# A change to a kernel

A Trainium2 kernel in raw Bass. Each change is traced through the code before it is run; then its result is given, and at the end why.

## The inputs

From the reference program:

~~~python
D_MODEL = 1024
BATCH = 1
SEQ = 256
DEPTH = 1
ATT_HEADS = 8
HEAD_DIM = 64
ATT_WIDTH = ATT_HEADS * HEAD_DIM
MOBA_BLOCK = 256
MOBA_TOPK = 3
MOBA_QCHUNK = 32
REL_BUCKETS = 32
REL_MAX_DIST = 128
SSM_WIDTH = D_MODEL // 2
SSM_GROUP = 16
SSM_GROUPS = SSM_WIDTH // SSM_GROUP
SSM_STATE = 64
DT_MIN = 1e-3
DT_MAX = 1e-1
N_BRANCH = 2
IN_WIDTH = 3 * ATT_WIDTH + SSM_WIDTH + N_BRANCH * D_MODEL
N_EXPERTS = 32
TOP_K = 4
D_FF = D_MODEL
SWIGLU_ALPHA = 1.702
SWIGLU_LIMIT = 7.0
MOE_BLOCK = 256
RMS_EPS = 1e-6
N_MOD = 6
kernel_name = "hybrid_s5_moba_moe_adaln_block"
_drawn_inputs = setup_inputs
def setup_inputs(seed: int = 0) -> dict:
    key = jax.random.key(seed)
    ks = iter(jax.random.split(key, 32))
    f32 = jnp.float32
    L, D, G, P, C = DEPTH, D_MODEL, SSM_GROUPS, SSM_STATE, SSM_GROUP
    def nrm(shape, scale):
        return jax.random.normal(next(ks), shape, f32) * scale
    return {
        "x": nrm((BATCH, SEQ, D), 1.0),
        "c": nrm((BATCH, D), 1.0),
        "rel_bias": nrm((REL_BUCKETS, ATT_HEADS), 0.5),
        "w_ada": nrm((L, D, N_MOD * D), 0.5 * D ** -0.5),
        "b_ada": nrm((L, N_MOD * D), 0.02),
        "g_pre_mix": 1.0 + nrm((L, D), 0.05),
        "g_post_mix": 1.0 + nrm((L, D), 0.05),
        "g_pre_ffn": 1.0 + nrm((L, D), 0.05),
        "g_post_ffn": 1.0 + nrm((L, D), 0.05),
        "w_in": nrm((L, D, IN_WIDTH), D ** -0.5),
        "ssm_a_re": -0.5 + nrm((L, G, P), 0.01),
        "ssm_a_im": math.pi * jnp.arange(P, dtype=f32)[None, None, :] + nrm((L, G, P), 0.01),
        "ssm_log_dt": jax.random.uniform(next(ks), (L, G), f32,
                                         minval=math.log(DT_MIN), maxval=math.log(DT_MAX)),
        "ssm_b_re": nrm((L, G, P, C), (2 * C) ** -0.5),
        "ssm_b_im": nrm((L, G, P, C), (2 * C) ** -0.5),
        "ssm_c_re": nrm((L, G, C, P), (2 * P) ** -0.5 * 4.0),
        "ssm_c_im": nrm((L, G, C, P), (2 * P) ** -0.5 * 4.0),
        "ssm_d": nrm((L, SSM_WIDTH), 1.0),
        "w_glu": nrm((L, SSM_WIDTH, 2 * SSM_WIDTH), SSM_WIDTH ** -0.5),
        "w_ssm_out": nrm((L, SSM_WIDTH, D), SSM_WIDTH ** -0.5),
        "w_att_out": nrm((L, ATT_WIDTH, D), ATT_WIDTH ** -0.5),
        "w_out": nrm((L, D, D), D ** -0.5),
        "w_router": nrm((L, D, N_EXPERTS), D ** -0.5),
        "b_router": nrm((L, N_EXPERTS), 0.01),
        "w_exp_in": nrm((L, N_EXPERTS, D, 2 * D_FF), D ** -0.5),
        "b_exp_in": nrm((L, N_EXPERTS, 2 * D_FF), 0.01),
        "w_exp_out": nrm((L, N_EXPERTS, D_FF, D), D_FF ** -0.5),
        "b_exp_out": nrm((L, N_EXPERTS, D), 0.01),
    }
def setup_inputs(seed=0):
    import zlib
    import numpy as np
    out = dict(_drawn_inputs(seed))
    spreads = {}
    factors = {'g_post_ffn': 4.236,
     'ssm_a_re': 6.972,
     'b_router': 4.014,
     'b_exp_in': 8.0,
     'b_exp_out': 8.0}
    for name, (base, spread) in spreads.items():
        noise = np.random.default_rng([zlib.crc32(name.encode()), seed]).standard_normal(out[name].shape)
        drawn = base * np.exp(spread * noise) if base else spread * noise
        out[name] = __import__('jax').numpy.asarray(drawn.astype(out[name].dtype))
    for name, factor in factors.items():
        out[name] = (out[name] * factor).astype(out[name].dtype)
    return out
~~~

## The kernel

This version passes the check below. Parts that the changes do not touch are left out, as marked.

~~~python
from contextlib import ExitStack
import math
import numpy as np
import concourse.bass as bass
from concourse import mybir
F32 = mybir.dt.float32
F32R = mybir.dt.float32r
I32 = mybir.dt.int32
U32 = mybir.dt.uint32
ALU = mybir.AluOpType
ACT = mybir.ActivationFunctionType
AX = mybir.AxisListType.X
P = 128
D = 1024
T = 256
TT = T // P
KD = D // P
HEADS, HD = 8, 64
# ... lines 19 to 21 left out
GROUPS, GC, GP = 32, 16, 64
ST = GROUPS * GP // P
BUCKETS, MAX_DIST = 32, 128
NE, TOPK, FF = 32, 4, 1024
CAP = P
LIMIT, ALPHA = 7.0, 1.702
EPS = 1e-6
MASKED = -1.0e30
NOWHERE = 1000.0
GELU_C = math.sqrt(2.0 / math.pi)
ROUND = 12582912.0
C_ID, C_ONE, C_TRI, C_IOTA = 0, P, 2 * P, 3 * P
C_EVEN = 4 * P
C_ODD = C_EVEN + 1
# ... lines 36 to 45 stand in the diff
HALVES = 12
HW = 2048
# ... lines 48 to 56 left out
    elif name not in ADA and name[:2] != "wo":
# ... lines 58 to 62 left out
def emptied(f):
    who = FILLS[f][2]
    return who, sum(x[2] == who for x in FILLS[:f + 1])
# ... lines 66 to 84 left out
class Steps:
    def __init__(self, eng, sem):
        self.eng, self.sem, self.n, self.at = eng, sem, 0, 0
    def do(self, ins):
        ins.then_inc(self.sem, 1)
        self.n += 1
    def settle(self):
        self.eng.wait_ge(self.sem, self.at + self.n)
def build(nc, x, c, rel_bias, w_ada, b_ada, g_pre_mix, g_post_mix, g_pre_ffn, g_post_ffn, w_in,
# ... lines 94 to 97 left out
    with ctx:
        def sb(name, shape, dt=F32):
            return ctx.enter_context(nc.sbuf_tensor(name, shape, dt))
        def sem(name):
            return ctx.enter_context(nc.semaphore(name))
        cst = sb("cst", [P, C_HOT])
        xs = sb("xs", [P, TT, D])
# ... lines 105 to 117 left out
        h2_hi, h2_lo = sb("h2_hi", [P, TT, D], F32R), sb("h2_lo", [P, TT, D], F32R)
        b1_hl = sb("b1_hl", [2 * NE, 2 * FF], F32R)
# ... lines 120 to 133 left out
        bank = [psum[:, i, :] for i in range(8)]
        bu_re, bu_im = psum[:, 0:2, 0:T], psum[:, 0:2, T:2 * T]
        at = [0]
        def carve(n, where=None):
            start = at[0] if where is None else where
            if where is None:
                at[0] += n
                assert at[0] <= 19712
            return work[:, start:start + n]
        ident = cst[:, C_ID:C_ID + P]
        ones = cst[:, C_ONE:C_ONE + P]
# ... lines 145 to 165 left out
        attn_flat = carve(2304)
# ... lines 167 to 169 left out
        turn_tmp = attn_flat[:, 1536:2048]
        btct = carve(2048)
# ... lines 172 to 178 stand in the diff
        b_bar = qk_flat[:, 512:1536].rearrange("p (r s c) -> p r s c", r=2, s=ST)
        b_tmp = qk_flat[:, 1536:1792].rearrange("p (s c) -> p s c", s=ST)
# ... lines 181 to 191 left out
        junk = ssm_flat[:, 2304:3328]
        hot = ssm_flat[0:BUCKETS + 1, 1600:1600 + N_HOT]
        gv = ssm_flat[:, 0:1024]
        gt_ = ssm_flat[:, 1024:2048]
# ... lines 196 to 198 left out
        acc = hT[:, :, :].rearrange("p k t -> p (k t)").rearrange("p (a n) -> p a n", a=TT)
# ... lines 200 to 211 left out
        b1_raw = tail[0:2 * NE, 0:2 * FF]
        b2all = tail[0:NE, 2 * FF:2 * FF + D]
        h2 = hT[:, :, :].rearrange("p k t -> p (k t)").rearrange("p (a n) -> p a n", a=TT)
# ... lines 215 to 220 left out
        ldt, cond_c, dcol = vcol[:, 0:16], vcol[:, 16:24], vcol[:, 24:28]
        are, aim = vcol[:, 28:44], vcol[:, 44:60]
        ss = little(2)
        ms = little(2)
        rstd = little(2)
# ... lines 226 to 241 left out
        slot_in = [sem(f"slot_in{s}") for s in range(MIX_SLOTS)]
        raw_in = [sem(f"raw_in{s}") for s in range(SLOTS)]
        lo_ready = [sem(f"lo_ready{s}") for s in range(SLOTS)]
        hi_ready, w_used = sem("hi_ready"), sem("w_used")
# ... lines 246 to 249 left out
        ada_summed, ada_done, ada_emptied, scaled = sem("ada_summed"), sem("ada_done"), sem("ada_emptied"), sem("scaled")
# ... lines 251 to 253 left out
        moe_in = sem("moe_in")
        fill_done, dve_emptied, act_emptied = sem("fill_done"), sem("dve_emptied"), sem("act_emptied")
        emptied_sem = {"dve": dve_emptied, "act": act_emptied}
        v_step, a_step, g_step = sem("v_step"), sem("a_step"), sem("g_step")
        relb_ready, vrow_ready = sem("relb_ready"), sem("vrow_ready")
        vrow_turned, vcol_ready, cond_ready = sem("vrow_turned"), sem("vcol_ready"), sem("cond_ready")
# ... lines 260 to 262 left out
        squares, rstd_ready, normed = sem("squares"), sem("rstd_ready"), sem("normed")
        h_turned, hT_ready, rT_ready = sem("h_turned"), sem("hT_ready"), sem("rT_ready")
        bu_done, bu_read, x_ready, y_done = sem("bu_done"), sem("bu_read"), sem("x_ready"), sem("y_done")
        y_read = sem("y_read")
        s_done, logits_ready, exp_done, probs_ready, p_turned, pT_ready = (
            sem("s_done"), sem("logits_ready"), sem("exp_done"), sem("probs_ready"), sem("p_turned"), sem("pT_ready"))
# ... lines 269 to 275 stand in the diff
        sel_ready, pick_ready, pick_t_ready = sem("sel_ready"), sem("pick_ready"), sem("pick_t_ready")
        h2_hi_ready, h2_ready, b1_hi_ready, b1_ready = sem("h2_hi_ready"), sem("h2_ready"), sem("b1_hi_ready"), sem("b1_ready")
# ... lines 278 to 296 left out
        def slot(s, k):
            return ring[:, s, :].rearrange("p (k n) -> p k n", k=k)
        block = ctx.enter_context(nc.Block())
        @block.sync
        def _(sp):
# ... lines 302 to 316 left out
            sp.dma_start(vrow[16:24, :], c.rearrange("o (k p) -> (o k) p", p=P)).then_inc(vec_in, 16)
            sp.dma_start(vrow[24:28, :], ssm_d.rearrange("o (k p) -> (o k) p", p=P)).then_inc(vec_in, 16)
            sp.dma_start(vrow[28:44, :], ssm_a_re[0].rearrange("(s a) p -> s (a p)", a=2)).then_inc(vec_in, 16)
            sp.dma_start(vrow[44:60, :], ssm_a_im[0].rearrange("(s a) p -> s (a p)", a=2)).then_inc(vec_in, 16)
            sp.dma_start(ldt_in, ssm_log_dt[0].rearrange("(s a) -> s a", a=2)).then_inc(vec_in, 16)
            sp.dma_start(cst[:, :], const[:, 0:C_HOT]).then_inc(const_in, 16)
            for a in range(TT):
                sp.dma_start(xs[:, a, :], x[0, a * P:(a + 1) * P, :]).then_inc(x_in, 16)
            for n, name in enumerate(MIX):
                s = n % MIX_SLOTS
                if n == MIX_SLOTS:
                    sp.wait_ge(bline_ready, 1)
                    sp.dma_start(bias_line, bline).then_inc(bias_out, 16)
                    sp.wait_ge(bias_out, 16)
                    sp.dma_start(bias_rows[:, :, 0:N_HOT],
                                 bias_line.rearrange("h (o n) -> h o n", o=1).broadcast_to([HEADS, P, N_HOT])
                                 ).then_inc(bias_out, 16)
# ... lines 334 to 340 stand in the diff
                sp.dma_start(slot(s, k), src.rearrange("(k p) n -> p k n", p=P)).then_inc(slot_in[s], 16)
            def load(e, hs):
                sp.dma_start(w_raw[:, hs % SLOTS, :].rearrange("p (k n) -> p k n", k=4 if hs < 8 else 2),
                             moe_source(e, hs)).then_inc(raw_in[hs % SLOTS], 16)
            def stream(i0, i1, e0):
                with sp.Fori(i0, i1 - 1) as i:
                    for hs in range(SLOTS, HALVES + SLOTS):
                        sp.wait_ge(lo_ready[hs % SLOTS], i * USES + hs // SLOTS)
                        load(i - e0 if hs < HALVES else i - e0 + 1, hs % HALVES)
                for hs in range(SLOTS, HALVES):
                    sp.wait_ge(lo_ready[hs % SLOTS], (i1 - 1) * USES + hs // SLOTS)
                    load(i1 - 1 - e0, hs)
            sp.wait_ge(x_ready, 8)
# ... lines 354 to 356 left out
            sp.wait_ge(route_ready, 1)
            more = sp.value_load(flag[0:1, 0:1], min_val=0, max_val=1)
            with sp.If(more > 0):
                for hs in range(SLOTS):
                    sp.wait_ge(lo_ready[hs], NE * USES)
                    load(0, hs)
                stream(NE, 2 * NE, NE)
            for a in range(TT):
                sp.wait_ge(out_ready, a + 1)
                sp.dma_start(out[0, a * P:(a + 1) * P, :], xs[:, a, :]).then_inc(stored, 16)
            sp.wait_ge(stored, 16 * TT)
        @block.gpsimd
        def _(pool):
            G = Steps(pool, g_step)
            gtt = pool.tensor_tensor
            def gchain(ins):
                G.do(ins)
                G.settle()
            gchain(pool.memset(relb, MASKED))
# ... lines 376 to 387 stand in the diff
            G.do(pool.tensor_copy(e_re, ec))
            gchain(pool.tensor_copy(e_im, es))
            def unit():
                G.do(gtt(n1, e_re, e_re, ALU.mult))
                gchain(gtt(n2, e_im, e_im, ALU.mult))
# ... lines 393 to 431 left out
            for n in range(8):
# ... lines 433 to 443 left out
                gtt(xi3, xi3, t3, ALU.add).then_inc(x_ready, 1)
                pool.wait_ge(x_ready, n + 1)
            pool.dma_start(row_g2, broadcast(g_post_ffn, 0, D)).then_inc(g_post_in, 16)
            bias_matrix(2)
            pool.wait_ge(y_done, 8)
            for r in range(2):
                pool.dma_start(b1_raw[r * NE:(r + 1) * NE, :], b_exp_in[0]).then_inc(moe_in, 16)
            for h in range(3, HEADS):
                bias_matrix(h)
            pool.wait_ge(ada_done, len(ADA))
            pool.dma_start(b2all, b_exp_out[0]).then_inc(moe_in, 16)
            pool.wait_ge(att_ready, 4)
            pool.dma_start(wr, w_router[0].rearrange("(k p) e -> p k e", p=P)).then_inc(moe_in, 16)
            pool.dma_start(br[:, :], b_router).then_inc(moe_in, 16)
            pool.wait_ge(merged_ready, 4)
            for a in range(TT):
                pool.dma_start(xs[:, a, :], x[0, a * P:(a + 1) * P, :]).then_inc(x_again, 16)
# ... lines 461 to 469 stand in the diff
                    pool.tensor_tensor(w_lo[:, POOL_SLOT, :], w_raw[:, POOL_SLOT, :], w_hi[:, POOL_SLOT, :].bitcast(F32),
                                       ALU.subtract).then_inc(lo_ready[POOL_SLOT], 1)
# ... lines 472 to 475 left out
            with pool.If(more > 0):
# ... lines 477 to 483 stand in the diff
            def arrive(name):
                n = MIX.index(name)
                pe.wait_ge(slot_in[n % MIX_SLOTS], 16 * (n // MIX_SLOTS + 1))
# ... lines 487 to 497 left out
            pe.wait_ge(hot_in, 16)
# ... lines 499 to 509 stand in the diff
                out_b = free_bank(f)
                w = slot(s, k_n)
# ... lines 512 to 573 left out
            def states_to_outputs(n):
                pe.wait_ge(x_ready, n + 1)
                j = n // 2
                if n % 2 == 0 and j >= 1:
                    pe.wait_ge(y_read, j)
# ... lines 579 to 588 left out
            for n, (name, b) in enumerate(seq):
# ... lines 590 to 593 left out
                    tokens(name, b, hT)
                else:
# ... lines 596 to 603 stand in the diff
                if h == 0:
                    pe.wait_ge(act_emptied, emptied(FILL[("v", 1)])[1])
                r = 64 * (h % 2)
                o = bank[6 + h % 2]
                for a in range(TT):
                    mm = pe.matmul(o[:, a * P:a * P + (a + 1) * P], qT[r:r + 64, h // 2, a * P:(a + 1) * P],
                                   kT[r:r + 64, h // 2, 0:(a + 1) * P], start=True, stop=True,
# ... lines 611 to 618 stand in the diff
                    if h % 2 == 0:
                        arrive(name)
# ... lines 621 to 632 left out
                mm.then_inc(p_turned, 1)
                pe.wait_ge(pT_ready, h + 1)
# ... lines 635 to 651 stand in the diff
                features("ao", b, 4, attT)
            pe.wait_ge(glu_ready, 1)
            arrive("so")
            for b in range(4):
                features("so", b, 4, gluT)
# ... lines 657 to 662 left out
            def turn_h2(a):
                pe.wait_ge(normed, TT + a + 1)
# ... lines 665 to 671 left out
            def logits(a):
# ... lines 673 to 675 left out
                pe.matmul(bank[a][:, 0:NE], ones[0:1, :], br[:, :], start=False, stop=True).then_inc(logit_done, 1)
            pe.wait_ge(ada_emptied, len(ADA))
# ... lines 678 to 782 left out
            def combine_last(i):
                pe.wait_ge(xe_ready, i + 2)
# ... lines 785 to 791 stand in the diff
            pe.wait_ge(b1_ready, 1)
            with pe.Fori(0, NE) as i:
# ... lines 794 to 802 left out
        def _(act):
# ... lines 804 to 812 left out
            act.activation(m4[:, 0:8], cond_c, ACT.Tanh, scale=0.5).then_inc(dt_ready, 1)
# ... lines 814 to 830 left out
            for r in range(2):
                if r == 0:
                    act.wait_ge(bc_turned, 1)
                act.activation(BT[:, r, :, :].rearrange("p j s -> p (j s)"), bank[r][:, :], ACT.Copy).then_inc(
# ... lines 835 to 837 left out
            for r in range(2):
                act.activation(CT[:, r, :, :].rearrange("p j s -> p (j s)"), bank[2 + r][:, :], ACT.Copy).then_inc(
                    *((a_step, 1) if r == 0 else (bc_ready, 1)))
            st.n += 1
            for g in range(4):
                act.wait_ge(h_turned, g + 1)
                act.activation(hT[:, 2 * g:2 * g + 2, :].rearrange("p k t -> p (k t)"), bank[6 + g % 2][:, :],
                               ACT.Copy).then_inc(hT_ready, 1)
            def empty(name, b, dst, func=ACT.Copy, scale=1.0):
                f = FILL[(name, b)]
                act.wait_ge(fill_done, f + 1)
                act.activation(dst, bank[4 + f % 2][:, :], func, scale=scale).then_inc(act_emptied, 1)
# ... lines 850 to 857 left out
            for b in range(2):
# ... lines 859 to 866 stand in the diff
                act.activation(lo[:, 0:P], lo[:, 0:P], ACT.Exp, bias=mx[:, 0:1], accum_out=sums[:, 0:1]).then_inc(exp_done, 1)
                act.activation(lo[:, P:3 * P], lo[:, P:3 * P], ACT.Exp, bias=mx[:, 1:2], accum_out=sums[:, 1:2]).then_inc(exp_done, 1)
                if h < 6:
                    name = ("ga1", "gs0", "gs1")[h // 2]
                    dst = two(ga_t, 2 + h) if h < 2 else two(gs_t, h - 2)
                    empty(name, h % 2, dst, ACT.Tanh, 0.5)
                else:
                    if h == 6:
                        act.wait_ge(gelu_out, 1)
                    for b in range(2):
                        if h == 6:
                            empty("glu", b, gv[:, 512 * b:512 * b + 512])
                        else:
                            empty("glu", 2 + b, gt_[:, 512 * b:512 * b + 512], ACT.Tanh, 0.25)
                act.wait_ge(p_turned, h + 1)
# ... lines 882 to 893 stand in the diff
                    act.wait_ge(fill_done, f + 1)
                    sq = act.activation(junk[:, 512 * n:512 * n + 512], bank[4 + f % 2], ACT.Square,
                                        accum_out=ss_y[:, 2 * a + n:2 * a + n + 1])
# ... lines 897 to 923 stand in the diff
                act.activation(w_hi[:, hs % SLOTS, :], w_raw[:, hs % SLOTS, :], ACT.Copy).then_inc(hi_ready, 1)
            def rows_in(i, part, done, n_done):
                act.wait_ge(done, i + 1)
                for n in range(2):
                    last = act.activation(part[:, 4 * n:4 * n + 4, :].rearrange("p k s -> p (k s)"), bank[6 + n], ACT.Copy)
                last.then_inc(n_done, 1)
            def gate_tanh(i, half):
                act.wait_ge(g_ready, 2 * i + (half + 1))
                act.activation(th_c, g_c, ACT.Tanh, scale=ALPHA / 2).then_inc(gate_th, 1)
# ... lines 933 to 936 left out
            def picks_in(i):
                act.wait_ge(pick_turned, i + 2)
                act.activation(two_gates, bank[2][:, T:T + 2], ACT.Copy, accum_out=gate_s)
                act.activation(pickT[:, :], bank[2][:, 0:T], ACT.Copy).then_inc(pickT_ready, 1)
# ... lines 941 to 966 left out
            def expert_last(i):
# ... lines 968 to 974 stand in the diff
                expert(i, True)
# ... lines 976 to 981 left out
                    expert_last(i)
# ... lines 983 to 989 stand in the diff
            tt, ts, stt = dve.tensor_tensor, dve.tensor_scalar, dve.scalar_tensor_tensor
            def chain(ins):
                V.do(ins)
                V.settle()
# ... lines 994 to 998 left out
            dve.wait_ge(vcol_ready, 1)
# ... lines 1000 to 1005 stand in the diff
            chain(ts(m1, theta, 1.0 / (2 * math.pi), ROUND, ALU.mult, ALU.add))
            chain(ts(m1, m1, -ROUND, None, ALU.add))
# ... lines 1008 to 1011 left out
            ts(theta, theta, 3.1415925, -3.1415925, ALU.min, ALU.max).then_inc(theta_ready, 1)
            dve.wait_ge(sine_ready, 3)
            chain(tt(ec, ec, ec, ALU.mult))
            ts(ec, ec, -2.0, 1.0, ALU.mult, ALU.add).then_inc(trig_ready, 1)
# ... lines 1016 to 1037 left out
            for r, (a, b, op) in enumerate(((0, 1, ALU.subtract), (1, 0, ALU.add))):
                V.do(tt(b_tmp, b_in[:, a, :, :], over_c(zre), ALU.mult))
                chain(tt(b_tmp2, b_in[:, b, :, :], over_c(zim), ALU.mult))
                for g in range(2):
                    rows = slice(64 * g, 64 * g + 64)
                    last = tt(b_bar[rows, r, :, GC * g:GC * g + GC], b_tmp[rows], b_tmp2[rows], op)
                    if r == 0 or g == 0:
                        chain(last)
            last.then_inc(bc_padded, 1)
            for r in range(2):
                for g in range(2):
                    last = ts(c_pad[:, r, :, 64 * g:64 * g + 64], c_in[:, r, :, :], cst[:, C_EVEN + g:C_EVEN + g + 1],
                              1.0 if r == 0 else -1.0, ALU.mult, ALU.mult)
            last.then_inc(bc_padded, 1)
            def sum_ada(n):
                name = ADA[n]
                m = MIX.index(name)
                acc_n = ada_acc[:, n % 2, :]
                w = slot(m % MIX_SLOTS, 8)
                dve.wait_ge(slot_in[m % MIX_SLOTS], 16 * (m // MIX_SLOTS + 1))
# ... lines 1058 to 1064 stand in the diff
                rows, r = len(ADA), ADA_ROW[name]
                stt(acc_n[0:rows], b_rows, ident[0:rows, r:r + 1], acc_n[0:rows], ALU.mult, ALU.add).then_inc(ada_summed, 1)
            def empty_ada(n):
                name = ADA[n]
                src = bank[ADA_BANK[n]]
                dve.wait_ge(ada_done, n + 1)
                v = slice(512 * (name[3] == "b"), 512 * (name[3] == "b") + 512)
                if name[:2] == "sh":
                    dve.tensor_copy(row_b[:, v], src).then_inc(ada_emptied, 1)
                    return
                row, g_in = {"sc1": (row_a, g_pre_in), "gt1": (row_g, g_mix_in), "sc2": (row_a, g_ffn_in),
                             "gt2": (row_g2, g_post_in)}[name[:3]]
                dve.wait_ge(g_in, 16)
                stt(row[:, v], src, 1.0 if name[:2] == "sc" else 0.0, row[:, v], ALU.add, ALU.mult).then_inc(ada_emptied, 1)
# ... lines 1079 to 1083 left out
            dve.wait_ge(rstd_ready, 2)
            dve.wait_ge(ada_emptied, 2)
            for a in range(TT):
                last = stt(xs[:, a, :], xs[:, a, :], rstd[:, a:a + 1], row_a[:, :], ALU.mult, ALU.mult)
            last.then_inc(scaled, 1)
            dve.wait_ge(scaled, 1)
# ... lines 1090 to 1110 left out
            def skip(j):
                dve.wait_ge(y_done, 2 * j + 2)
                stt(uT[:, j, :], uT[:, j, :], dcol[:, j:j + 1], bank[2][:, 0:T],
                    ALU.mult, ALU.add).then_inc(y_read, 1)
            tp3 = by_tile(tp)
            for n in range(8):
# ... lines 1117 to 1132 left out
                for m in range(2):
                    decay = rho[:, 2 * n + m:2 * n + m + 1].broadcast_to([P, T])
                    for z in (zr, zi):
                        v = z[:, m * T:(m + 1) * T]
                        last = dve.tensor_tensor_scan(v, decay, v, 0.0, ALU.mult, ALU.add)
                        if m == 0 or z is zr:
# ... lines 1139 to 1154 stand in the diff
                if h >= 2:
                    dve.wait_ge(p_turned, h - 1)
                lo = lg_m[h % 2]
                stt(lo, bank[6 + h % 2][:, 0:3 * P], HD ** -0.5, bias_m[h % 2], ALU.mult, ALU.add).then_inc(logits_ready, 1)
                dve.wait_ge(logits_ready, h + 1)
                V.do(dve.reduce_max(m1[:, 0:1], lo[:, 0:P], AX))
                chain(dve.reduce_max(m1[:, 1:2], lo[:, P:3 * P], AX))
                ts(mx, m1[:, 0:2], -1.0, None, ALU.mult).then_inc(max_ready, 1)
                dve.wait_ge(exp_done, 2 * h + 2)
                chain(dve.reciprocal(m2[:, 0:2], sums))
# ... lines 1165 to 1176 stand in the diff
            dve.wait_ge(act_emptied, emptied(FILL[("glu", 3)])[1])
            stt(gv, gt_, 1.0, gv, ALU.add, ALU.mult).then_inc(glu_ready, 1)
            dve.wait_ge(act_emptied, emptied(FILL[("ao", 3)])[1])
            chain(stt(ao_flat, ta_flat, 1.0, ao_flat, ALU.add, ALU.mult))
            for b in range(4):
                f = FILL[("so", b)]
                v = slice(512 * b, 512 * b + 512)
                dve.wait_ge(fill_done, f + 1)
                stt(gs_flat[:, v], gs_flat[:, v], 1.0, bank[4 + f % 2][:, :], ALU.add, ALU.mult).then_inc(dve_emptied, 1)
# ... lines 1186 to 1201 stand in the diff
                chain(dve.max(top[:, a, :], lgr[:, a, :]))
                V.do(dve.max_index(idx[:, a, :], top[:, a, :], lgr[:, a, :]))
                ts(ms2[:, a:a + 1], top[:, a, 0:1], -1.0, None, ALU.mult).then_inc(top_ready, 1)
            dve.wait_ge(top_ready, 2)
            V.settle()
# ... lines 1207 to 1209 left out
            for a in range(TT):
                chain(ts(topx[:, a, 0:TOPK], topx[:, a, 0:TOPK], m2[:, a:a + 1], None, ALU.mult))
                for j in range(TOPK):
                    key = idf[:, a, j:j + 1]
                    if j == 0:
                        chain(ts(msk[:, a, :], iota[:, 0:NE], key, None, ALU.is_equal))
                        chain(ts(gat[:, a, :], iota[:, 0:NE], key, topx[:, a, 0:1], ALU.is_equal, ALU.mult))
                    else:
                        chain(stt(msk[:, a, :], iota[:, 0:NE], key, msk[:, a, :], ALU.is_equal, ALU.add))
# ... lines 1219 to 1231 stand in the diff
                V.do(ts(pick_t[:, a, :], ones, 0.0, None, ALU.mult))
            V.do(dve.tensor_copy(ident_r[:, :], ident))
            V.do(tt(sel_table, ident[0:2 * NE, 0:NE + 1], ident[0:2 * NE, NE:2 * NE + 1], ALU.add))
            V.settle()
# ... lines 1236 to 1244 left out
            V.settle()
            for a in range(TT):
                for h in range(2):
                    V.do(tt(gate_hl[:, a, h * NE:(h + 1) * NE, 1], gat[:, a, :],
                            gate_hl[:, a, h * NE:(h + 1) * NE, 0].bitcast(F32), ALU.subtract))
# ... lines 1250 to 1262 stand in the diff
                   ).then_inc(lo_ready[hs % SLOTS], 1)
            def one_hots(dst, i, ready):
                for a in range(TT):
                    last = ts(dst[:, a, :], iota, row_of[:, a, bass.ds(i, 1)], None, ALU.is_equal)
                last.then_inc(ready, 1)
            def clamp(i, half):
                dve.wait_ge(up_done, 4 * i + (2 * half + 2))
                ts(g_c, bank[2 * half][:, :], LIMIT, None, ALU.min).then_inc(g_ready, 1)
# ... lines 1271 to 1275 left out
            def swish(i, half):
                dve.wait_ge(gate_th, 2 * i + (half + 1))
                V.settle()
                stt(act_t[:, 512 * half:512 * half + 512], th_c, 1.0, u_c, ALU.add, ALU.mult).then_inc(act_ready, 1)
            def act_low(i, half):
# ... lines 1281 to 1283 left out
                tt(v, bank[half], hi.bitcast(F32), ALU.subtract).then_inc(aT_ready, 1)
            def out_low(i):
                for n in range(2):
                    v = slice(512 * n, 512 * n + 512)
                    dve.wait_ge(y_hi_ready, 2 * i + (n + 3))
                    last = stt(y_lo[:, v], bank[4 + n], gate_s, y_hi[:, v].bitcast(F32), ALU.mult, ALU.subtract)
# ... lines 1290 to 1328 left out
            def expert_last(i):
                out_low(i)
# ... lines 1331 to 1336 stand in the diff
            expert_last(NE - 1)
# ... lines 1338 to 1343 left out
            dve.drain()
# ... lines 1345 to 1352 stand in the diff
        "w_ssm_out", "w_att_out", "w_out", "w_router", "b_router", "w_exp_in", "b_exp_in", "w_exp_out", "b_exp_out"]
# ... lines 1354 to 1370 left out
~~~

## The check

Each version is built for the chip and then run in the instruction-level simulator with its race detector on. The run must end, and the outputs must be finite and agree with the reference within bounds. A version can fail by a data race, a semaphore race, a deadlock, NaN or inf, wrong values, a read of memory that it has not written, or a refusal by the build. The simulator fills memory that was never written with NaN and refuses most reads of bytes that still belong to an earlier tile.

## Change 1, to the kernel above

~~~diff
--- before.py
+++ after.py
@@ -36,10 +36,12 @@
 C_HOT = C_ODD + 1
 N_HOT = 2 * T - 1
 C_N = C_HOT + N_HOT
-MIX = ["sc1a", "sc1b", "sh1a", "sh1b", "u", "q", "gt1a", "k", "gt1b", "v", "sh2a", "ga0", "sh2b", "ga1",
-       "sc2a", "gs0", "sc2b", "gt2a", "gs1", "gt2b", "glu", "ao", "so", "wo0", "wo1"]
+MIX = ["sc1a", "sc1b", "sh1a", "sh1b", "u", "gt1a", "q", "gt1b", "k", "sh2a", "v", "sh2b", "ga0", "ga1",
+       "sc2a", "gs0", "sc2b", "gs1", "gt2a", "glu", "gt2b", "ao", "so", "wo0", "wo1"]
 ADA = ["sc1a", "sc1b", "sh1a", "sh1b", "gt1a", "gt1b", "sh2a", "sh2b", "sc2a", "sc2b", "gt2a", "gt2b"]
-ADA_BANK = [4, 5, 4, 5, 3, 3, 3, 0, 1, 0, 1, 0]
+ADA_BANK = [4, 5, 4, 5, 3, 3, 3, 3, 0, 1, 0, 1]
+SPLIT_ADA = 4
+ADA_HEAD = {0: 8, 1: 9, 3: 10, 5: 11}
 ADA_ROW = {n: 2 * ["sh1", "sc1", "gt1", "sh2", "sc2", "gt2"].index(n[:3]) + (n[3] == "b") for n in ADA}
 MIX_SLOTS = 4
 PW = 4096
@@ -172,7 +174,7 @@
         BT = btct[:, 0:1024].rearrange("p (r j s) -> p r j s", r=2, j=4)
         CT = btct[:, 1024:2048].rearrange("p (r j s) -> p r j s", r=2, j=4)
         row_g2 = btct[:, 0:1024]
-        carve(1024)
+        cond_b = carve(1024)[:, 0:512].rearrange("p (k m) -> p k m", k=KD // 2)
         ada_acc = carve(1024).rearrange("p (b n) -> p b n", b=2)
         b_rows = carve(512)[0:len(ADA), :]
         b_in = qk_flat[:, 0:512].rearrange("p (r s c) -> p r s c", r=2, s=ST)
@@ -269,7 +271,7 @@
         pv_done, att_ready, max_ready = sem("pv_done"), sem("att_ready"), sem("max_ready")
         gelu_in, gelu_th, gelu_out = sem("gelu_in"), sem("gelu_th"), sem("gelu_out")
         glu_ready, merged_ready = sem("glu_ready"), sem("merged_ready")
-        x1_ready = sem("x1_ready")
+        x1_ready, x1_squares = sem("x1_ready"), sem("x1_squares")
         logit_done, top_ready, topexp, mask_ready, rank_done, route_ready = (
             sem("logit_done"), sem("top_ready"), sem("topexp"), sem("mask_ready"), sem("rank_done"), sem("route_ready"))
         gates_turned, gT_ready, b2_done, acc_init = sem("gates_turned"), sem("gT_ready"), sem("b2_done"), sem("acc_init")
@@ -334,7 +336,8 @@
                 if n >= MIX_SLOTS:
                     before = MIX[n - MIX_SLOTS]
                     if before in ADA:
-                        sp.wait_ge(ada_summed, ADA.index(before) + 1)
+                        m = ADA.index(before)
+                        sp.wait_ge(ada_done if m < SPLIT_ADA else ada_summed, m + 1)
                     else:
                         sp.wait_ge(fill_done, used_up(n - MIX_SLOTS))
                 src, k = source(name)
@@ -376,12 +379,12 @@
             pool.dma_start(relb[0:BUCKETS, :], rel_bias).then_inc(relb_ready, 16)
             gchain(pool.memset(nhalf, -0.5))
             pool.dma_start(row_g[:, :], broadcast(g_post_mix, 0, D)).then_inc(g_mix_in, 16)
-            def root(n, bias, slot_n):
-                pool.wait_ge(squares, slot_n + 1)
+            def root(n, bias):
                 gchain(pool.tensor_scalar(ms[:, n:n + 1], ss[:, n:n + 1], 1.0 / D, bias, ALU.mult, ALU.add))
                 gtt(rstd[:, n:n + 1], ms[:, n:n + 1], nhalf[:, 0:1], ALU.pow).then_inc(rstd_ready, 1)
             for n in range(TT):
-                root(n, EPS, n)
+                pool.wait_ge(squares, n + 1)
+                root(n, EPS)
             G.do(pool.memset(tab_c[:, :, 0:1], 1.0))
             G.do(pool.memset(tab_s[:, :, 0:1], 0.0))
             pool.wait_ge(trig_ready, 1)
@@ -461,9 +464,12 @@
             for n in range(TT):
                 pool.wait_ge(squares, TT + n + 1)
                 gchain(gtt(ss[:, n:n + 1], ss_y[:, 2 * n:2 * n + 1], ss_y[:, 2 * n + 1:2 * n + 2], ALU.add))
-                root(n, 4.0 * EPS, TT + n)
-            for n in range(TT):
-                root(n, EPS, 2 * TT + n)
+                root(n, 4.0 * EPS)
+                pool.wait_ge(x1_squares, n + 1)
+                root(n, EPS)
+            pool.wait_ge(b1_hi_ready, 1)
+            low = slice(NE, 2 * NE)
+            gtt(b1_hl[low, :], b1_raw[low, :], b1_hl[low, :].bitcast(F32), ALU.subtract).then_inc(b1_ready, 1)
             def low_parts(i):
                 for hs in range(POOL_SLOT, HALVES, SLOTS):
                     pool.wait_ge(hi_ready, i * HALVES + (hs + 1))
@@ -477,7 +483,8 @@
                 with pool.Fori(NE, 2 * NE) as i:
                     low_parts(i)
             for n in range(TT):
-                root(n, EPS, 6 + n)
+                pool.wait_ge(squares, 2 * TT + n + 1)
+                root(n, EPS)
         @block.tensor
         def _(pe):
             seen = {s: 0 for s in range(MIX_SLOTS)}
@@ -499,11 +506,19 @@
             pe.matmul(bank[6][0:HEADS, 0:N_HOT], relb, hot,
                       start=True, stop=True).then_inc(bline_done, 1)
             def ada(n):
-                pe.wait_ge(ada_summed, n + 1)
                 before = [m for m in range(n) if ADA_BANK[m] == ADA_BANK[n]]
                 if before:
                     pe.wait_ge(ada_emptied, before[-1] + 1)
-                pe.matmul(bank[ADA_BANK[n]], ones, ada_acc[:, n % 2, :], start=True, stop=True).then_inc(ada_done, 1)
+                if n < SPLIT_ADA:
+                    if n == 0:
+                        pe.wait_ge(cond_ready, 1)
+                    m = MIX.index(ADA[n])
+                    pe.wait_ge(slot_in[m], 16)
+                    w = slot(m, 8)
+                    for k in range(KD // 2):
+                        pe.matmul(bank[ADA_BANK[n]], cond_b[:, k, :], w[:, KD // 2 + k, :], start=k == 0, stop=False)
+                pe.wait_ge(ada_summed, n + 1)
+                pe.matmul(bank[ADA_BANK[n]], ones, ada_acc[:, n % 2, :], start=n >= SPLIT_ADA, stop=True).then_inc(ada_done, 1)
             def features(name, b, k_n, rhs):
                 s = MIX.index(name) % MIX_SLOTS
                 f = FILL[(name, b)]
@@ -596,8 +611,8 @@
                     features(name, b, 8, hT)
                 if n >= 1:
                     states_to_outputs(n - 1)
-                if n in (2, 4, 6):
-                    ada(3 + n // 2)
+                if n % 2:
+                    ada(4 + n // 2)
             def scores(h):
                 if h >= 2:
                     pe.wait_ge(pT_ready, h - 1)
@@ -611,8 +626,9 @@
                                    tile_position=(r, 0))
                 mm.then_inc(s_done, 1)
             scores(0)
+            scores(1)
             for h in range(HEADS):
-                if h < HEADS - 1:
+                if 0 < h < HEADS - 1:
                     scores(h + 1)
                 if h < 6:
                     name = ("ga1", "gs0", "gs1")[h // 2]
@@ -635,17 +651,17 @@
                 if h % 2 == 0 and h >= 2:
                     pe.wait_ge(att_ready, h // 2)
                 if h == 0:
-                    pe.wait_ge(ada_emptied, 7)
+                    pe.wait_ge(ada_emptied, 8)
                 r = 64 * (h % 2)
                 o = bank[3][r:r + 64, 0:T]
                 pe.matmul(o, vv[:, 0, h * HD:(h + 1) * HD], pt_m[h % 2][:, 0:T], start=True, stop=False,
                           tile_position=(0, r))
                 pe.matmul(o[:, P:T], vv[:, 1, h * HD:(h + 1) * HD], pt_m[h % 2][:, T:3 * P],
                           start=False, stop=True, tile_position=(0, r)).then_inc(pv_done, 1)
-                if h < 5:
+                if h in ADA_HEAD:
                     if h == 0:
                         pe.wait_ge(bu_read, 8)
-                    ada(7 + h)
+                    ada(ADA_HEAD[h])
             pe.wait_ge(att_ready, 4)
             arrive("ao")
             for b in range(4):
@@ -785,7 +801,7 @@
                 combine(i)
             pe.wait_ge(gT_ready, 1)
             turn_picks(-1, 0)
-            pe.wait_ge(acc_init, 1)
+            pe.wait_ge(acc_init, 2)
             pe.wait_ge(h2_ready, 1)
             gather(0, h2_hi, gather_hi)
             gather(0, h2_lo, gather_lo)
@@ -859,8 +875,6 @@
                 empty("v", b, vv[:, b, :])
             for b in range(2):
                 empty("ga0", b, two(ga_t, b), ACT.Tanh, 0.5)
-            act.wait_ge(gelu_in, 1)
-            act.activation(gt_, gt_, ACT.Tanh, scale=GELU_C).then_inc(gelu_th, 1)
             for h in range(HEADS):
                 act.wait_ge(max_ready, h + 1)
                 lo = lg_m[h % 2]
@@ -882,12 +896,19 @@
                 if h >= 2:
                     act.wait_ge(pv_done, h - 1)
                 act.activation(pt_m[h % 2], bank[6 + h % 2][:, 0:3 * P], ACT.Copy).then_inc(pT_ready, 1)
+                if h == 0:
+                    act.wait_ge(gelu_in, 1)
+                    act.activation(gt_, gt_, ACT.Tanh, scale=GELU_C).then_inc(gelu_th, 1)
                 if h % 2 == 1:
                     act.wait_ge(pv_done, h + 1)
                     j = h // 2
                     act.activation(attT[:, j, :], bank[3][:, 0:T], ACT.Copy).then_inc(att_ready, 1)
             for b in range(4):
                 empty("ao", b, two(aoT, b))
+            def square_x1(n):
+                act.wait_ge(x1_ready, n + 1)
+                act.activation(junk, xs[:, n, :], ACT.Square, accum_out=ss[:, n:n + 1]).then_inc(x1_squares, 1)
+                act.wait_ge(x1_squares, n + 1)
             for a in range(TT):
                 for n in range(2):
                     f = FILL[(f"wo{n}", a)]
@@ -897,27 +918,31 @@
                     if n:
                         sq.then_inc(squares, 1)
                     empty(f"wo{n}", a, y_sb[:, a, 512 * n:512 * n + 512])
-                act.wait_ge(squares, TT + a + 1)
-            for n in range(TT):
-                act.wait_ge(x1_ready, n + 1)
-                act.activation(junk, xs[:, n, :], ACT.Square, accum_out=ss[:, n:n + 1]).then_inc(squares, 1)
-                act.wait_ge(squares, 2 * TT + n + 1)
+                    if a == 1 and n == 0:
+                        act.wait_ge(act_emptied, emptied(f)[1])
+                        square_x1(0)
+            act.wait_ge(squares, TT + 2)
+            square_x1(1)
             for a in range(TT):
                 for n in range(2):
                     act.wait_ge(h_turned, 4 + 2 * a + n + 1)
                     act.activation(rT[:, 4 * n:4 * n + 4, a * P:(a + 1) * P],
                                    bank[6 + n].rearrange("p (k t) -> p k t", k=4), ACT.Copy).then_inc(rT_ready, 1)
+            act.wait_ge(normed, 2 * TT)
+            act.activation(h2_hi[:, :, :], h2, ACT.Copy).then_inc(h2_hi_ready, 1)
+            act.wait_ge(moe_in, 80)
+            act.wait_ge(logit_done, 2)
+            act.activation(b1_hl[:, :], b1_raw, ACT.Copy).then_inc(b1_hi_ready, 1)
             for a in range(TT):
                 act.wait_ge(top_ready, a + 1)
                 act.activation(topx[:, a, 0:TOPK], top[:, a, 0:TOPK], ACT.Exp, bias=ms2[:, a:a + 1],
                                accum_out=sums[:, a:a + 1]).then_inc(topexp, 1)
             act.wait_ge(gates_turned, 1)
             act.activation(gT[:, :], bank[2][0:NE, 0:T], ACT.Copy).then_inc(gT_ready, 1)
-            act.wait_ge(normed, 2 * TT)
-            act.activation(h2_hi[:, :, :], h2, ACT.Copy).then_inc(h2_hi_ready, 1)
-            act.wait_ge(moe_in, 80)
-            act.wait_ge(logit_done, 2)
-            act.activation(b1_hl[:, :], b1_raw, ACT.Copy).then_inc(b1_hi_ready, 1)
+            act.wait_ge(h2_ready, 1)
+            act.wait_ge(b2_done, 1)
+            for q in (2, 3, 0, 1):
+                act.activation(acc[:, q // 2, 512 * (q % 2):512 * (q % 2) + 512], bank[4 + q], ACT.Copy).then_inc(acc_init, 1)
             def high(i, hs):
                 act.wait_ge(raw_in[hs % SLOTS], i * (16 * USES) + (16 * (hs // SLOTS) + 16))
                 act.wait_ge(w_used, i * HALVES + (hs + 1))
@@ -968,7 +993,6 @@
                 picks_in(i)
                 out_high(i)
                 rows_in(i + 1, xe_lo, gather_lo, xe_ready)
-            act.wait_ge(acc_init, 1)
             act.sem_inc(w_used, SLOTS)
             rows_in(0, xe_hi, gather_hi, xe_hi_ready)
             with act.Fori(0, NE) as i:
@@ -983,7 +1007,7 @@
             act.wait_ge(normed, 3 * TT)
             for n in range(TT):
                 act.activation(act_t, acc[:, n, :], ACT.Square, accum_out=ss[:, n:n + 1]).then_inc(squares, 1)
-                act.wait_ge(squares, 3 * TT + n + 1)
+                act.wait_ge(squares, 2 * TT + n + 1)
         @block.vector
         def _(dve):
             V = Steps(dve, v_step)
@@ -1000,6 +1024,9 @@
             dve.wait_ge(dt_ready, 2)
             chain(stt(cond_c, m4[:, 0:8], 1.0, cond_c, ALU.add, ALU.mult))
             chain(ts(cond_c, cond_c, 0.5, None, ALU.mult))
+            for k in range(KD // 2):
+                last = ts(cond_b[:, k, :], ones, cond_c[:, KD // 2 + k:KD // 2 + k + 1], None, ALU.mult)
+            last.then_inc(cond_ready, 1)
             V.do(ts(lam, are, -1e-4, None, ALU.min))
             chain(tt(theta, aim, ldt, ALU.mult))
             tt(rho, lam, ldt, ALU.mult).then_inc(theta_ready, 1)
@@ -1058,7 +1085,7 @@
                 if n >= 2:
                     dve.wait_ge(ada_done, n - 1)
                 chain(ts(acc_n, w[:, 0, :], cond_c[:, 0:1], None, ALU.mult))
-                for k in range(1, KD):
+                for k in range(1, KD // 2 if n < SPLIT_ADA else KD):
                     chain(stt(acc_n, w[:, k, :], cond_c[:, k:k + 1], acc_n, ALU.mult, ALU.add))
                 if n == 0:
                     dve.wait_ge(b_rows_in, 16)
@@ -1139,16 +1166,17 @@
                             V.do(last)
                 last.then_inc(z_ready, 1)
                 dve.wait_ge(z_ready, n + 1)
-                if n in (1, 3, 5):
+                if n % 2 == 0:
                     sum_ada(4 + n // 2)
-                elif n in (2, 4, 6):
-                    empty_ada(3 + n // 2)
-            skip(3)
+                elif n < 7:
+                    empty_ada(4 + n // 2)
             yv = uT.rearrange("p j t -> p (j t)")
-            dve.wait_ge(y_read, 4)
-            chain(tt(gt_, yv, yv, ALU.mult))
-            chain(ts(gt_, gt_, 0.044715, 1.0, ALU.mult, ALU.add))
-            tt(gt_, gt_, yv, ALU.mult).then_inc(gelu_in, 1)
+            def gelu():
+                skip(3)
+                dve.wait_ge(y_read, 4)
+                chain(tt(gt_, yv, yv, ALU.mult))
+                chain(ts(gt_, gt_, 0.044715, 1.0, ALU.mult, ALU.add))
+                tt(gt_, gt_, yv, ALU.mult).then_inc(gelu_in, 1)
             def head(h):
                 dve.wait_ge(s_done, h + 1)
                 dve.wait_ge(bias_in[h % 2], 32 * (h // 2 + 1))
@@ -1165,12 +1193,16 @@
                 V.do(ts(lo[:, 0:P], lo[:, 0:P], m2[:, 0:1], None, ALU.mult))
                 ts(lo[:, P:3 * P], lo[:, P:3 * P], m2[:, 1:2], None, ALU.mult).then_inc(probs_ready, 1)
                 V.settle()
+            waiting = 7
             for h in range(HEADS):
-                if h < 5:
-                    sum_ada(7 + h)
-                if 1 <= h < 6:
-                    empty_ada(6 + h)
                 head(h)
+                if h == 0:
+                    gelu()
+                if waiting:
+                    empty_ada(waiting)
+                waiting = ADA_HEAD.get(h)
+                if waiting:
+                    sum_ada(waiting)
                 if h == 0:
                     dve.wait_ge(gelu_th, 1)
                     stt(yv, gt_, 1.0, yv, ALU.add, ALU.mult).then_inc(gelu_out, 1)
@@ -1186,16 +1218,19 @@
                 dve.wait_ge(dve_emptied, emptied(f)[1])
                 stt(ao_flat[:, v], gs_flat[:, v], 0.25, ao_flat[:, v], ALU.mult, ALU.add).then_inc(merged_ready, 1)
             dve.wait_ge(x_again, 16 * TT)
-            for a in range(TT):
-                dve.wait_ge(rstd_ready, TT + a + 1)
+            dve.wait_ge(ada_emptied, len(ADA))
+            for a in range(TT):
+                dve.wait_ge(rstd_ready, TT + 2 * a + 1)
                 dve.wait_ge(act_emptied, emptied(FILL[("wo1", a)])[1])
                 chain(stt(y_sb[:, a, :], y_sb[:, a, :], rstd[:, a:a + 1], row_g[:, :], ALU.mult, ALU.mult))
                 tt(xs[:, a, :], xs[:, a, :], y_sb[:, a, :], ALU.add).then_inc(x1_ready, 1)
-            dve.wait_ge(ada_emptied, len(ADA))
-            for a in range(TT):
-                dve.wait_ge(rstd_ready, 2 * TT + a + 1)
+                dve.wait_ge(rstd_ready, TT + 2 * a + 2)
                 chain(stt(h2[:, a, :], xs[:, a, :], rstd[:, a:a + 1], row_a[:, :], ALU.mult, ALU.mult))
                 tt(h2[:, a, :], h2[:, a, :], row_b[:, :], ALU.add).then_inc(normed, 1)
+            dve.wait_ge(h2_hi_ready, 1)
+            for a in range(TT):
+                last = tt(h2_lo[:, a, :], h2[:, a, :], h2_hi[:, a, :].bitcast(F32), ALU.subtract)
+            last.then_inc(h2_ready, 1)
             for a in range(TT):
                 dve.wait_ge(logit_done, a + 1)
                 chain(dve.tensor_copy(lgr[:, a, :], bank[a][:, 0:NE]))
@@ -1219,13 +1254,6 @@
                         chain(ts(one_hot, iota[:, 0:NE], key, topx[:, a, j:j + 1], ALU.is_equal, ALU.mult))
                         chain(tt(gat[:, a, :], gat[:, a, :], one_hot, ALU.add))
             dve.sem_inc(mask_ready, 1)
-            dve.wait_ge(h2_hi_ready, 1)
-            for a in range(TT):
-                last = tt(h2_lo[:, a, :], h2[:, a, :], h2_hi[:, a, :].bitcast(F32), ALU.subtract)
-            last.then_inc(h2_ready, 1)
-            dve.wait_ge(b1_hi_ready, 1)
-            low = slice(NE, 2 * NE)
-            tt(b1_hl[low, :], b1_raw[low, :], b1_hl[low, :].bitcast(F32), ALU.subtract).then_inc(b1_ready, 1)
             dve.wait_ge(rank_done, 1)
             V.do(dve.memset(row_of, NOWHERE))
             for a in range(TT):
@@ -1250,13 +1278,7 @@
                 V.do(ts(row_of[:, a, NE:2 * NE], row_of[:, a, 0:NE], -float(CAP), None, ALU.add))
             chain(dve.reduce_max(m1[:, 0:1], bank[3][:, 2 * NE:3 * NE], AX))
             ts(flag[:, 0:1], m1[:, 0:1], float(CAP), None, ALU.is_gt).then_inc(route_ready, 1)
-            dve.wait_ge(h2_ready, 1)
-            dve.wait_ge(b2_done, 1)
-            for q in range(4):
-                V.do(dve.tensor_copy(acc[:, q // 2, 512 * (q % 2):512 * (q % 2) + 512], bank[4 + q][:, :]))
-            V.settle()
             dve.sem_inc(pick_t_ready, 1)
-            dve.sem_inc(acc_init, 1)
             def low_part(i, hs):
                 dve.wait_ge(hi_ready, i * HALVES + (hs + 1))
                 tt(w_lo[:, hs % SLOTS, :], w_raw[:, hs % SLOTS, :], w_hi[:, hs % SLOTS, :].bitcast(F32), ALU.subtract
@@ -1331,6 +1353,7 @@
                 for q in range(4):
                     add_up(i, q)
             one_hots(pick, 0, pick_ready)
+            dve.wait_ge(acc_init, 4)
             start = V.n
             with dve.Fori(0, NE) as i:
                 expert(i, i, True)
@@ -1345,8 +1368,8 @@
             dve.sem_inc(normed, TT)
             for a in range(TT):
                 dve.wait_ge(rstd_ready, 3 * TT + a + 1)
-                stt(acc[:, a, :], acc[:, a, :], rstd[:, a:a + 1], row_g2, ALU.mult, ALU.mult).then_inc(acc_init, 1)
-                dve.wait_ge(acc_init, 2 + a)
+                stt(acc[:, a, :], acc[:, a, :], rstd[:, a:a + 1], row_g2, ALU.mult, ALU.mult).then_inc(scaled, 1)
+                dve.wait_ge(scaled, 2 + a)
                 tt(xs[:, a, :], xs[:, a, :], acc[:, a, :], ALU.add).then_inc(out_ready, 1)
 _INS = ["x", "c", "rel_bias", "w_ada", "b_ada", "g_pre_mix", "g_post_mix", "g_pre_ffn", "g_post_ffn", "w_in",
         "ssm_a_re", "ssm_a_im", "ssm_log_dt", "ssm_b_re", "ssm_b_im", "ssm_c_re", "ssm_c_im", "ssm_d", "w_glu",
~~~

### Trace

1. Hunks in order.
- `MIX` reordered; `ADA_BANK` changed; `SPLIT_ADA`, `ADA_HEAD` added.
- `cond_b` [128, 4, 128] takes a spare carve.
- New semaphore `x1_squares`.
- SP frees slots of ADA 0–3 on `ada_done`.
- Pool: the waits leave `root`; roots interleave per tile; the `b1_hl` subtract arrives; final waits `squares` 5, 6.
- PE: `ada` split for n<4, called at odd n and `ADA_HEAD`; `scores(1)` hoisted; `ada_emptied` 8; `acc_init` 2.
- ACT: gelu tanh moves into h=0; `square_x1`; `h2_hi`, `b1_hl` earlier; `acc` copies from banks 6, 7, 4, 5; `acc_init` wait removed.
- DVE: writes `cond_b`; shorter `sum_ada`; `gelu()`; new ADA schedule; `rstd_ready` counts; `h2_lo` earlier; `acc_init` 4; tail on `scaled`.

2. Split ADA. Is `cond_b` written before PE reads it? DVE writes k=0..3 after the chained `cond_c` update, `last.then_inc(cond_ready, 1)`; PE waits `cond_ready` 1 at n=0. Other uses of `cond_ready` are not printed. `slot(m, 8)` is [128, 8, 512], so each output is one bank. DVE sums k=0..3 plus bias, PE adds k=4..7 with `start=k == 0`, then `ones` with `start=False`: all eight chunks once. The Trainium skill, PSUM — Partial Sum Buffer, warns that a second `first_mm` in an open bank makes the next matmul overwrite; no matmul lies between these five. Banks 4, 5, 4, 5: n=2 and n=3 wait `ada_emptied` 1 and 2 before the first write. PE now reads the slot, and SP waits `ada_done` m+1, which follows `ada_summed` m+1, so both readers are finished.

3. Ring against consumers. Indices: 4 u, 5 gt1a, 6 q, 7 gt1b, 8 k, 9 sh2a, 10 v, 11 sh2b, 12 ga0, 13 ga1, 14 sc2a, 15 gs0, 16 sc2b, 17 gs1, 18 gt2a, 19 glu, 20 gt2b. `seq` is left out. DVE sums 4, 5, 6, 7 at n=0, 2, 4, 6 and empties 4, 5, 6 at n=1, 3, 5; PE runs them at n=1, 3, 5, 7. Load 9 needs sum 4, load 11 sum 5, load 13 sum 6, load 15 sum 7. In the heads, sum 8 (h=0) needs load 14 after v; sum 9 (h=1) load 16 after ga0; sum 10 (h=3) load 18, behind load 17 which needs ga1 (h=1); sum 11 (h=5) load 20, behind load 19 which needs gs0 (h=3). Every load depends on earlier work: no cycle.

4. Bank 3. `ada(5..7)` wait `ada_emptied` 5, 6, 7. PV at h=0 waits 8, raised by `empty_ada(7)` after `head(0)` and `gelu()`; `head(0)` needs `s_done` 1, `bias_in` and `exp_done` 2, none behind PV. ADA 8–11 use banks 0, 1, 0, 1 behind `bu_read` 8; 10 and 11 wait `ada_emptied` 9, 10. `waiting` runs 7, 8, 9, None, 10, None, 11, None, giving twelve empties.

5. Gelu. DVE h=0: `skip(3)` waits `y_done` 8, then `y_read` 4, `gelu_in`. ACT reaches its `gelu_in` wait after raising `pT_ready` 1, which needs `probs_ready` 1, issued before `gelu()`. DVE's `gelu_th` wait is then met. No printed head line writes bank 2 during the later `skip(3)`. `gt_` is rewritten at h=7, behind `gelu_out` at h=6. `scores(1)` was already the first action of h=0, so PE order is unchanged.

6. Norm chain by hand. `squares` is 2, `rstd_ready` 2. ACT a=0 raises `squares` 3; pool sums `ss[:,0]`, `rstd_ready` 3; DVE (waits 3, `act_emptied` of wo1,0) raises `x1_ready` 1; ACT at a=1, n=0 runs `square_x1(0)`; pool `rstd_ready` 4; DVE waits 4. Tile 1: `squares` 4, `rstd_ready` 5, `x1_ready` 2, `x1_squares` 2, `rstd_ready` 6. The tail gives `squares` 5, 6 and `rstd_ready` 7, 8, equal to `3 * TT + a + 1`. Is `rstd[:,0]` overwritten under DVE? Its read is chained before `x1_ready`, which precedes `x1_squares` 1. ACT's write of `ss[:,0]` follows pool's read through `rstd_ready` 3.

7. `junk`, with the `squares` wait after a=0 removed. The a=1, n=0 square rewrites `junk[:, 0:512]` after `fill_done` f+1; that fill reuses the bank of f−2 through `free_bank`, whose body is left out, and that bank's empty follows the earlier square in ACT's strict FIFO. The whole-`junk` write sits behind `act.wait_ge(act_emptied, emptied(f)[1])`, the next half write behind `x1_squares` 1, and `square_x1(1)` behind `squares` 4.

8. `h2[:,0]` is now written while wo for tile 1 may run. `h2` is `hT`, read by the projections up to gs1 at h=5, upstream of `merged_ready`. The placement of `y_sb` and the wo operands is left out. `row_a`, `row_b` are covered by `ada_emptied` 12 ahead of the loop.

9. Router order. ACT: `rT` copies, `normed` 4, `h2_hi`, `moe_in` 80 (five DMAs × 16), `logit_done` 2, `b1_hl`, `top_ready`. DVE waits `h2_hi_ready`, which needs none of its later work. Pool's subtract has SBUF operands only, all on partitions 32–63, the same form as its `w_lo` subtract; its inputs are ordered by `b1_hi_ready`, and PE keeps `wait_ge(b1_ready, 1)`. What later overlays `tail` is left out.

10. `acc` init. ACT overwrites `h2` after `h2_ready` 1, which covers the DVE read and the `h2_hi` copy; PE's turns ended at `h_turned` 8. `b2_done` 1 covers the banks. One FIFO engine raises `acc_init`, so 2 means banks 6 and 7 are read, the banks `rows_in` shows the gathers use. `acc_init` 4 precedes DVE's `add_up`, and DVE's `out_low` read of banks 4, 5. PE's later writes there depend on ACT results queued behind the copies.

11. Removed DVE block: `h2_ready`, `b2_done`, `V.settle()`. `sem_inc(pick_t_ready)` is a sequencer action and signals no completion, but `chain(dve.reduce_max(...))` has settled `pick_t` and `row_of`; only `flag` is in flight, and it carries `route_ready`. ACT lost its `acc_init` wait before `sem_inc(w_used)`; `rows_in(0, ...)` still waits `gather_hi` before any `high`. `scaled` stands at 1, so the tail waits 2, 3 match their own increments.

12. Weighing. No printed line gives a cycle, a count mismatch or an unordered pair. The riskiest new access is PE's gather into banks 6, 7 beside ACT's copies, closed by the order `(2, 3, 0, 1)` with `pe.wait_ge(acc_init, 2)`; next is the `rstd` reuse, closed by `pool.wait_ge(x1_squares, n + 1)`. Remaining risk lies in unprinted overlays of `tail` and `y_sb`, which would show as a data race. The version should pass.

Verdict before the run: it passes the check (chance of passing: 75 in 100).

### Result

The version failed with a data race.

~~~text
RaceCondition: Serialization hazard (Pool instruction with Q7 core 0 reading SBUF partitions 32-47 then Pool instruction with Q7 core 2 reading SBUF partitions 32-47): the earlier instruction is Pool instruction #226 and engine Pool is only synchronized with Pool instructions through #225 when the current instruction issues; two Q7 cores both reading, or both writing, the same 16 SBUF partitions at the same time can corrupt data and hang the Pool engine (seen on trn2 hardware). Make the Pool engine wait for the earlier instruction's completion before it issues the current one.
Earlier instruction:
I-735 :  PL TensorTensor wait:S[b1_hi_ready]>=1 out=[dt.float32r@b1_hl_set+65536:[[2048, 32], [1, 2048]]] in=[dt.float32@tail_set+98304:[[3072, 32], [1, 2048]], dt.float32@b1_hl_set+65536:[[2048, 32], [1, 2048]]] op=AluOpType.subtract  update:S[b1_ready]++1
Current instruction:
I-746 :  PL TensorTensor wait:S[hi_ready]>=R[Pool_tmp_743] out=[dt.float32r@w_lo_set+6144:[[8192, 128], [1, 2048]]] in=[dt.float32@w_raw_set+6144:[[8192, 128], [1, 2048]], dt.float32@w_hi_set+6144:[[8192, 128], [1, 2048]]] op=AluOpType.subtract  update:S[lo_ready3]++1
~~~

## Trying a fix

The earlier instruction, Pool #226 (I-735), is the `b1_hl` subtract that the change moved to Pool; the current one is I-746, the `w_lo` subtract. With `low = slice(NE, 2 * NE)` the first starts at partition 32, so Q7 core 0 reads 32-47 and core 1 reads 48-63. The second starts at partition 0, so cores 2 and 3 read those partitions. Between them `low_parts` waits only `hi_ready`; nothing makes Pool wait for `b1_ready`, and Pool is synchronized only through #225. Step 9 missed the differing start. A repair can wait for the subtract's completion before `low_parts`. Directly behind the subtract one wait covers both passes and keeps the move. The reverse boundary is ordered: `b1_hi_ready` follows `normed` 4 and thus `rstd_ready` 6.

~~~diff
--- before.py
+++ after.py
@@ -471,4 +471,5 @@
             low = slice(NE, 2 * NE)
             gtt(b1_hl[low, :], b1_raw[low, :], b1_hl[low, :].bitcast(F32), ALU.subtract).then_inc(b1_ready, 1)
+            pool.wait_ge(b1_ready, 1)
             def low_parts(i):
                 for hs in range(POOL_SLOT, HALVES, SLOTS):
~~~

`b1_ready` is raised once, on completion of the subtract, so Pool's wait for 1 orders all its cores before the first `w_lo` subtract. PE's wait for the same count is unaffected, and the wait depends only on `b1_hi_ready`, already awaited, so it adds no cycle. Later `w_lo` subtracts and final roots start at partition 0. What remains is a race hidden by this stop, likely in unprinted `tail` overlays or in the expert loop and the `scaled` tail. Chance of passing: 86 in 100.

The patched version passed the check.

The run confirms the cure: Pool waits for the subtract's completion before any `w_lo` subtract, so the order itself is supplied and the check is not merely quieted. The patched version was not run on a chip. The move to Pool stays. Given up is any overlap between the tail of the subtract and Pool's later work. The race that the forecast feared behind this one did not show in the simulator. That the final roots start at partition 0 rests on the allocation of `ss`, `ms` and `rstd` by `little`, whose body is left out.

## Why change 1 failed

The case turns on the rule in the message: two Q7 cores must not both read, or both write, the same 16 partitions at once, even where the tensors differ. Before the change this subtract ran on DVE, so it took no Q7 core. The Trainium skill, GPSIMD Engine Reference, agrees that consecutive Pool instructions are no barrier between cores. Whether they meet on a chip depends on timing.

The trace in hindsight. Step 9 went wrong at "the same form as its `w_lo` subtract": `w_lo[:, POOL_SLOT, :]` spans all 128 partitions from 0. The step checked the inputs (`b1_hi_ready`) and the consumer (PE's `b1_ready` wait), and never checked the order against the next Pool instruction.

Step 11 noted that `rows_in(0, ...)` waits `gather_hi`, but that gather precedes `pe.wait_ge(b1_ready, 1)` and orders nothing here. The counts in steps 3, 4 and 6 recount correctly.

Step 12's "No printed line gives a cycle, a count mismatch or an unordered pair" is false too: both Pool subtracts are printed, with no printed wait between them for the first one's completion. The `tail` and `y_sb` overlays that it named as the remaining risk are unchanged in the patched version, where the simulator did not flag them.

To carry over. When an instruction moves to Pool, compare the start partitions of its operands with those of the Pool instructions before and after it. Where different cores would both read, or both write, the same 16 partitions, the later instruction must be ordered after the earlier one's completion, by a direct wait, through other waits or by an explicit drain, even if the two share no tensor.
